# A change to a kernel

A Trainium2 kernel in raw Bass. Each change is traced through the code before it is run; then its result is given, and at the end why.

## The inputs

From the reference program:

~~~python
D_MODEL = 1024
BATCH = 1
SEQ = 512
DEPTH = 2
N_MIXERS = 2
N_MLA_LAYERS = (DEPTH + N_MIXERS - 1) // N_MIXERS
N_RNN_LAYERS = DEPTH // N_MIXERS
N_HEADS = 16
Q_LORA = 384
KV_LORA = 256
QK_NOPE = 64
QK_ROPE = 32
QK_HEAD = QK_NOPE + QK_ROPE
V_HEAD = 64
ROPE_THETA = 10000.0
Q_BLOCK = 128
D_RNN = D_MODEL
RNN_BLOCKS = 4
RNN_BW = D_RNN // RNN_BLOCKS
CONV_W = 4
LRU_C = 8.0
N_EXPERTS = 32
N_GROUPS = 8
EXPERTS_PER_GROUP = N_EXPERTS // N_GROUPS
TOP_K = 2
D_EXPERT = 512
MOE_BLOCK = 128
EPS = 1e-6
kernel_name = "hybrid_mla_rglru_grouped_moe_adaln"
~~~

The reference program's inputs, by name, type and shape:

~~~text
x: float32 [1, 512, 1024]
c: float32 [1, 1024]
positions: int32 [1, 512]
norm_mix: float32 [2, 1024]
norm_ffn: float32 [2, 1024]
w_ada: float32 [2, 1024, 6144]
b_ada: float32 [2, 6144]
mla_w_in: float32 [1, 1024, 672]
mla_q_a_norm: float32 [1, 384]
mla_kv_a_norm: float32 [1, 256]
mla_w_q_b: float32 [1, 384, 1536]
mla_w_kv_b: float32 [1, 256, 2048]
mla_q_norm: float32 [1, 96]
mla_k_norm: float32 [1, 96]
mla_w_o: float32 [1, 1024, 1024]
rnn_w_in: float32 [1, 1024, 2048]
rnn_conv_w: float32 [1, 4, 1024]
rnn_conv_b: float32 [1, 1024]
rnn_lam_f: float32 [1, 1024]
rnn_w_rf: float32 [1, 4, 256, 256]
rnn_b_rf: float32 [1, 1024]
rnn_w_if: float32 [1, 4, 256, 256]
rnn_b_if: float32 [1, 1024]
rnn_lam_b: float32 [1, 1024]
rnn_w_rb: float32 [1, 4, 256, 256]
rnn_b_rb: float32 [1, 1024]
rnn_w_ib: float32 [1, 4, 256, 256]
rnn_b_ib: float32 [1, 1024]
rnn_w_o: float32 [1, 1024, 1024]
w_router: float32 [1024, 32]
router_bias: float32 [32]
moe_w_gu: float32 [2, 32, 1024, 1024]
moe_w_dn: float32 [2, 32, 512, 1024]
~~~

## The kernel

This version passes the check below. Parts that the changes do not touch are left out, as marked.

~~~python
from contextlib import ExitStack
import numpy as np
import concourse.bass as bass
from concourse import mybir
P = 128
F32 = mybir.dt.float32
I32 = mybir.dt.int32
ALU = mybir.AluOpType
ACT = mybir.ActivationFunctionType
AX = mybir.AxisListType
D = 1024
SEQ = 512
KT = D // P
TT = SEQ // P
HALF = 512
# ... lines 16 to 29 left out
PI_IN = 3.1415925
_p0 = float(np.floor(TWO_PI * 2 ** 7) / 2 ** 7)
_p1 = float(np.floor((TWO_PI - _p0) * 2 ** 18) / 2 ** 18)
PI_PARTS = (_p0, _p1, TWO_PI - _p0 - _p1)
# ... lines 34 to 39 stand in the diff
QD = D // TILES
QF = FE // TILES
HEAVY = 20
TRIPLE = 9
# ... lines 44 to 52 left out
BLOCKS = [(o, j) for o in RUN for j in range(CAP[o])]
NB = len(BLOCKS)
NU = NB // TILES
assert sorted(RUN) == list(range(NE)) and NB == NU * TILES == sum(CAP)
assert max(column(o, j) for o, j in BLOCKS) < OVCOL
assert len({column(o, j) for o, j in BLOCKS}) == NB
# ... lines 59 to 62 left out
PLACE = {_o: _n for _n, _o in enumerate(ORDER)}
RING = 3
IN_SLOT = [len(range(_s, NE, RING)) for _s in range(RING)]
LAST = {_o: max(n for n, b in enumerate(BLOCKS) if b[0] == _o) for _o in ORDER}
PLACED = (NB - 2, NB - 1)
SCATTERS = [len([n for n in range(NB) if n % 4 == r and n not in PLACED]) for r in range(4)]
# ... lines 69 to 82 left out
STAGES = {}
# ... lines 84 to 86 left out
    STAGES[name] = len(OWNER)
# ... lines 88 to 140 left out
def before_in_bank(g):
    return max((n for n in range(g) if BANK[n] == BANK[g]), default=-1)
# ... lines 143 to 145 left out
def trunk(nc, x, c, positions, norm_mix, norm_ffn, w_ada, b_ada, mla_w_in, mla_q_a_norm, mla_kv_a_norm,
# ... lines 147 to 150 left out
    with ctx:
        def sb(name, shape, dt=F32):
            return ctx.enter_context(nc.sbuf_tensor(name, shape, dt))
        def sem(name):
            return ctx.enter_context(nc.semaphore(name))
        ps = ctx.enter_context(nc.psum_tensor("ps", [P, 8, HALF], F32))
# ... lines 157 to 163 left out
        x_tok = sb("x_tok", [P, TT, D])
        gate_bc = sb("gate_bc", [P, 2, D])
        ident = sb("ident", [P, P])
        ones = sb("ones", [P, P])
        before = sb("before", [P, P])
# ... lines 169 to 183 left out
        std = sb("std", [P, TT])
        rstd = sb("rstd", [P, TT])
        eps = sb("eps", [P, 1])
# ... lines 187 to 280 left out
        xn_rnn = view(arena, 10240, TT, D)
# ... lines 282 to 321 left out
        yo = view(arena, 16384, 4, QD)
# ... lines 323 to 325 left out
        y_tiles = view(ring_gu1, 0, TT, 2 * D)
        no_rows = view(mla_big, TT * NE, QD)
        last_token = mla_small[:, 508:510]
        last_hot = view(arena, 13312, 2, SEQ)
# ... lines 330 to 332 left out
        S = {}
        for name in (
                "x_in", "c_in", "rows_in", "misc_in", "brow_in", "gate_biased", "pool_const", "mrow_set", "mrow_in", "c_ready", "ada_in0", "ada_in1",
                "ada_in2", "ada_in3", "cols_made", "ffn_in", "more_pe", "more_pool",
                "ada_used", "unit", "a_free", "d_free", "dve_order", "act_order", "pool_order", "pool_step", "cols_set",
                "mod_ready", "resid_ready", "ss_ready", "rstd_ready", "xn_ready", "w_in_in", "w_qb_in", "w_kvb_in",
# ... lines 339 to 345 stand in the diff
                "stage_in2", "stage_used", "acc1_zero", "acc1_bias", "y_in0", "y_in1", "y_in2", "y_in3", "ov_done", "out_done", "zero_set", "zeroed", "last_hot_ready",
                "wx_in", "wg_in", "wr_in", "xc_ready", "gz_ready", "gs_ready", "gelu_ready", "t_ready", "p_ready1", "rc_ready", "st_ready",
                "y_ready", "lam_abs", "lam_exp"):
            S[name] = ctx.enter_context(nc.semaphore(name))
        OV = [{n: ctx.enter_context(nc.semaphore(f"more{l}_{n}")) for n in (
            "w_in", "idx", "gathered", "xT_made", "xT_ready", "gu_done", "sil", "hmid", "hmidT",
            "dn_done", "yo", "scattered")} for l in range(2)]
        block = ctx.enter_context(nc.Block())
        def bank(g):
            return ps[:, BANK[g], :]
        def chunk(u, k):
            return slice(k, D, KT) if u else slice(k * P, (k + 1) * P)
        def counts(value):
            return not (isinstance(value, int) and value <= 0)
        def emptied(g):
            who, n = evacuated(g)
            return S["a_free" if who == "A" else "d_free"], n
# ... lines 363 to 370 left out
            def then(ins):
                n[0] += 1
                ins.then_inc(S[name], 1)
                eng.wait_ge(S[name], n[0])
            return then
        def at(i):
            return slice(i, i + 1) if isinstance(i, int) else bass.ds(i, 1)
        NORM_XN = (xn_mla, xn_moe, xn_rnn, xn_moe)
# ... lines 379 to 407 left out
        def _(sp):
# ... lines 409 to 417 left out
            sp.dma_start(x_tok[:, :, :], x[0].rearrange("(i p) d -> p i d", p=P)).then_inc(S["x_in"], 16)
# ... lines 419 to 442 left out
            for l in range(2):
                if l == 0:
# ... lines 445 to 471 left out
                    sp.wait_ge(S["cond_saved"], 16 * TILES)
                    sp.dma_start(gu_halves[1], gu_rows(l, 2)[:, KT * HALF:KT * D]).then_inc(S["gu_in2"], 16)
                    sp.dma_start(DN[2].rearrange("p k n -> p (k n)"), dn_rows(l, 2)).then_inc(S["dn_in2"], 16)
                else:
                    sp.wait_ge(S["resid_ready"], 2 * TT)
# ... lines 477 to 503 left out
                sp.wait_ge(S["order_ready"], l + 1)
# ... lines 505 to 516 left out
                            sp.dma_start(GU[0].rearrange("p k n -> p (k n)"), gu_rows(l, e)).then_inc(o["w_in"], 16)
                            sp.dma_start(DN[0].rearrange("p k n -> p (k n)"), dn_rows(l, e)).then_inc(o["w_in"], 16)
                sp.wait_ge(S["more_pe"], l + 1)
                for n in range(MORE_PLACE + RING, NE):
# ... lines 521 to 527 stand in the diff
                    sp.wait_ge(S["dn_done"], gone(NE - RING, l))
# ... lines 529 to 536 stand in the diff
        def _(pool):
            then = in_order(pool, "pool_order")
            g = nc.gpsimd
            g.memset(mrows[:, :], 1.0).then_inc(S["mrow_set"], 1)
            then(g.memset(ident[:, :], 0.0))
            then(g.memset(ones[:, :], 1.0))
            then(g.affine_select(out=ident[:, :], in_=ident[:, :], compare_op=ALU.not_equal, fill=1.0, base=0,
                                 pattern=[[-1, P]], channel_multiplier=1))
            then(g.affine_select(out=before[:, :], in_=ones[:, :], compare_op=ALU.is_gt, fill=0.0, base=0,
                                 pattern=[[1, P]], channel_multiplier=-1))
            def iota(t, pattern, base, cm):
                then(g.iota(t, pattern=pattern, base=base, channel_multiplier=cm,
# ... lines 549 to 553 left out
            iota(row_id[:, :], [[0, TILES], [1, ROWS]], 0, 0)
# ... lines 555 to 559 left out
            for q in range(TILES):
                then(g.memset(pquart[q * ROWS:(q + 1) * ROWS, :], float(q)))
            for n in range(RH):
                then(g.memset(inv_freq[:, n:n + 1], float(np.float32(10000.0 ** (-n / RH)))))
            g.memset(eps[:, :], EPS).then_inc(S["pool_const"], 1)
# ... lines 565 to 591 left out
            for l in range(2):
# ... lines 593 to 613 left out
                def scatter(n):
                    col = column(*BLOCKS[n])
                    pool.wait_ge(S["yo_ready"], NB * l + n + 1)
# ... lines 617 to 633 left out
                with pool.Fori(0, MAX_EXTRA // GROUP) as group:
                    with pool.If(n_more > group * GROUP):
                        with pool.Fori(group * GROUP, group * GROUP + GROUP) as u:
                            g.tensor_copy(idx_in[0:ROWS, :], tok_idx[0:ROWS, bass.ds(u + OVCOL, 1)]).then_inc(o["idx"], 1)
# ... lines 638 to 643 left out
                            pool.wait_ge(o["yo"], u + 1)
# ... lines 645 to 651 left out
                pool.wait_ge(S["scattered0"], 16 * (NB // 4 * l + MORE_UNIT + 1))
# ... lines 653 to 667 left out
        def _(pe):
            mm, tr = nc.tensor.matmul, nc.tensor.transpose
# ... lines 670 to 674 left out
            tr(bank(g)[:, 0:NVROW], vrows[:, :], ident[0:NVROW, 0:NVROW]).then_inc(S["unit"], 1)
            tr(bank(g + 1)[:, 0:48], brows[:, :], ident[0:48, 0:48]).then_inc(S["unit"], 1)
            tr(bank(g + 2)[:, 0:7], mrows[:, :], ident[0:7, 0:7]).then_inc(S["unit"], 1)
# ... lines 678 to 682 left out
            def norm_transposes(u, ks=range(KT)):
                xn = NORM_XN[u]
                for k in ks:
                    g = STAGES[f"norm{u}"] + k
                    if before_in_bank(g) >= 0:
                        pe.wait_ge(*emptied(before_in_bank(g)))
# ... lines 689 to 693 left out
            def shift_logits(l):
                g = STAGES[f"shift{l}"]
                pe.wait_ge(*emptied(before_in_bank(g)))
                pe.wait_ge(S["route_ready"], l + 1)
                mm(bank(g)[:, 0:NE], ones[:, :], shift_sum, start=True, stop=True).then_inc(S["unit"], 1)
            def tile_transposed(l, i):
                pe.wait_ge(S["resid_ready"], 8 * l + i + 1)
# ... lines 701 to 732 left out
                    tile_logits(l, TT - 2).then_inc(S["unit"], 1)
                    tile_transposed(l, TT - 1)
                    fold_logits(l, 0, range(TT - 1))
                    tile_logits(l, TT - 1).then_inc(S["unit"], 1)
# ... lines 737 to 757 left out
            def lat_tile(i):
                for hf, width in enumerate((HALF, LAT - HALF)):
                    g = STAGES[f"lat{i}"] + hf
                    pe.wait_ge(*emptied(before_in_bank(g)))
# ... lines 762 to 767 left out
            def lat_transposes(i):
                for last_unit in last_of(f"lat{i}", 2):
                    pe.wait_ge(*emptied(last_unit))
                for part, chunks in enumerate((range(0, 3), range(3, 5))):
                    g = STAGES[f"latT{i}"] + part
                    pe.wait_ge(*emptied(before_in_bank(g)))
# ... lines 774 to 776 left out
            def q_tile(i):
                pe.wait_ge(*emptied(STAGES[f"latT{i}"]))
                for n in range(3):
                    g = STAGES[f"q{i}"] + n
                    pe.wait_ge(*emptied(before_in_bank(g)))
# ... lines 782 to 791 left out
            for n in range(2):
                g = STAGES["ffncols0"] + n
                pe.wait_ge(*emptied(before_in_bank(g)))
# ... lines 795 to 804 left out
            def kv_unit(n, i):
                g = STAGES["kv"] + 4 * n + i
                pe.wait_ge(*emptied(before_in_bank(g)))
# ... lines 808 to 813 left out
            def gate_row(n):
                g = STAGES["gate0"] + n
                pe.wait_ge(*emptied(before_in_bank(g)))
# ... lines 817 to 907 left out
            def conditioning_rows():
                pe.wait_ge(S["stage_used"], 6 * KT)
                for n in range(3):
                    g = STAGES["cond1"] + n
                    pe.wait_ge(*emptied(before_in_bank(g)))
                    for s_ in range(TILES):
                        ch, hf = divmod(TILES * n + s_, 2)
                        last = mm(bank(g)[s_ * ROWS:(s_ + 1) * ROWS, :], ones[:, 0:ROWS],
                                  acc1[ch][:, hf * HALF:(hf + 1) * HALF], start=True, stop=True)
                    last.then_inc(S["unit"], 1)
# ... lines 918 to 925 stand in the diff
                                pe.wait_ge(*emptied(before_in_bank(g)))
                            last = tr(bank(g)[:, i * P:(i + 1) * P], xn_rnn[:, i, chunk(1, k)], ident[:, :])
                            if i == TT - 1:
                                last.then_inc(S["unit"], 1)
                    def channels(name, b, w, w_sem):
                        pe.wait_ge(S[w_sem], 16 * (b + 1))
                        for m in range(2):
                            g = STAGES[f"{name}{b}"] + m
                            if before_in_bank(g) >= 0:
                                pe.wait_ge(*emptied(before_in_bank(g)))
                            for k in range(KT):
                                if name == "xb" and b == 0 and m == 0:
                                    pe.wait_ge(*emptied(STAGES["norm2"] + k))
                                last = mm(bank(g), w[:, k, m * P:(m + 1) * P], hT[:, k, :],
# ... lines 940 to 942 left out
                    for b in range(NBLK):
# ... lines 944 to 948 left out
                        for n in range(8):
                            mat, m = divmod(n, 2)
                            g = STAGES[f"rg{b}"] + n
                            if before_in_bank(g) >= 0:
                                pe.wait_ge(*emptied(before_in_bank(g)))
                            for k in range(2):
                                last = mm(bank(g), w_rg[:, 2 * mat + k, m * P:(m + 1) * P], xc_[b % 2][:, k, :],
# ... lines 956 to 960 left out
                    for ks in (range(ready), range(ready, KT)):
                        if ks[0]:
                            pe.wait_ge(S["y_ready"], NBLK)
                        for n in range(2 * TT):
                            i, hf = divmod(n, 2)
                            g = STAGES[f"proj1_{n}"]
                            if ks[0] == 0:
                                pe.wait_ge(*emptied(before_in_bank(g)))
# ... lines 969 to 974 left out
                pe.wait_ge(S["chosen_ready"], l + 1)
                g = STAGES[f"rank{l}"]
                for n in range(2):
                    pe.wait_ge(*emptied(before_in_bank(g + n)))
# ... lines 979 to 982 left out
                pe.wait_ge(S["pre_ready"], l + 1)
                mm(bank(g)[:, 0:NE], ones[:, :], chosen_sums[:, 3, 0:NE], start=True, stop=True).then_inc(S["unit"], 1)
                mm(later, ones[:, :], chosen_sums[:, 0:TT - 1, 0:NE], start=False, stop=True).then_inc(S["unit"], 1)
                def pick_rows(t, hf):
                    g = picked_bank(l, t, hf)
                    pe.wait_ge(*emptied(before_in_bank(g)))
                    for i in range(TT):
                        pe.wait_ge(S["picks_ready"], 2 * TT * l + TT * t + i + 1)
# ... lines 991 to 1008 left out
                def slots_products():
                    g = STAGES[f"slots{l}"]
                    pe.wait_ge(*emptied(before_in_bank(g)))
                    for n in range(2 * TT):
                        pe.wait_ge(S["hot_ready"], 2 * TT * l + n + 1)
# ... lines 1014 to 1021 left out
                base = NB * l
# ... lines 1023 to 1030 left out
                def gate_up(pb, rows, w, ks):
                    for k in ks:
                        pair = w[:, k, :].rearrange("p (two s f) -> p two s f", two=2, s=TILES)
# ... lines 1034 to 1043 left out
                def block_down(n):
                    o, j = BLOCKS[n]
                    place = PLACE[o]
                    pe.wait_ge(S["hmidT_ready"], base + n + 1)
                    if j == 0:
                        pe.wait_ge(S[f"dn_in{place % RING}"], dn_landed(place, l))
                    if base + n >= 2:
                        pe.wait_ge(S["yo_ready"], base + n - 1)
# ... lines 1052 to 1054 left out
                def more_blocks():
# ... lines 1056 to 1058 left out
                    with pe.Fori(0, MAX_EXTRA // GROUP) as group:
                        with pe.If(n_more > group * GROUP):
                            with pe.Fori(group * GROUP, group * GROUP + GROUP) as u:
# ... lines 1062 to 1067 left out
                                gate_up(2, xgT[:, MORE_SET, :, 0:ROWS], GU[0], range(KT)).then_inc(o["gu_done"], 1)
                                pe.wait_ge(o["hmidT"], u + 1)
                                down(5, hmidT[:, 0, :], DN[0]).then_inc(o["dn_done"], 1)
                                pe.wait_ge(o["yo"], u + 1)
                    pe.sem_inc(S["more_pe"], 1)
                pe.sem_inc(OV[l]["dn_done"], 1)
                for n in range(NB):
# ... lines 1075 to 1077 left out
                    if n == MORE_BLOCK + 1:
                        block_down(n - 1)
                        pe.wait_ge(S["yo_ready"], base + n)
# ... lines 1081 to 1089 left out
                    if base + n >= 2:
                        pe.wait_ge(S["hmid_ready"], base + n - 1)
                    mine_rows = xgT[:, t % 2, :, q * ROWS:(q + 1) * ROWS]
# ... lines 1093 to 1096 left out
                    if n == TILES - 1:
                        slots_products()
                        pick_rows(1, 1)
# ... lines 1100 to 1117 stand in the diff
            A = nc.scalar.activation
            act.wait_ge(S["c_in"], 16)
            A(c_act[:, :], c_raw[:, :], ACT.Silu).then_inc(S["c_ready"], 1)
# ... lines 1121 to 1133 left out
            for n, src in enumerate((mla_q_norm, mla_k_norm)):
# ... lines 1135 to 1142 left out
            def rms_stats(u):
                xn = NORM_XN[u]
                for i in range(TT):
                    if u == 0:
                        act.wait_ge(S["x_in"], 16)
                    else:
                        act.wait_ge(S["resid_ready"], 4 * (u - 1) + i + 1)
                    last = A(xn[:, i, :], x_tok[:, i, :], ACT.Square, accum_out=ss[:, i:i + 1])
                then(last)
                A(std[:, :], ss[:, :], ACT.Sqrt, bias=eps[:, :], scale=1.0 / D).then_inc(S["ss_ready"], 1)
# ... lines 1153 to 1160 left out
            for i in range(TT):
                A(xn_mla[:, i, :], x_tok[:, i, :], ACT.Copy, scale=rstd[:, i:i + 1]).then_inc(S["xn_ready"], 1)
            modulated(0)
            def latT_out(i):
                g = STAGES[f"latT{i}"]
                act.wait_ge(S["unit"], g + 1)
                for ch in range(3):
                    last = A(latT[:, ch, i * P:(i + 1) * P], bank(g)[:, ch * P:(ch + 1) * P], ACT.Copy,
                             scale=mcols[:, ch:ch + 1])
# ... lines 1170 to 1174 left out
            def q_tile_out(i):
                act.wait_ge(S["lat_scaled"], i + 1)
                g = STAGES[f"q{i}"]
                for n in range(3):
                    act.wait_ge(S["unit"], g + n + 1)
                    A(q_flat[:, (3 * i + n) * HALF:(3 * i + n + 1) * HALF], bank(g + n), ACT.Copy,
                      scale=lat_r[:, 0, i:i + 1]).then_inc(S["a_free"], 1)
                act.wait_ge(S["a_free"], evacuated(g + 2)[1])
                head_squares(i, sq_tmp[:, i % 2, :], q_flat[:, i * H * QK:(i + 1) * H * QK])
            for i in range(TT):
                g = STAGES[f"lat{i}"]
                act.wait_ge(S["unit"], g + 1)
                A(lat[:, i, 0:HALF], bank(g), ACT.Copy).then_inc(S["a_free"], 1)
# ... lines 1188 to 1196 left out
                if i == 1:
# ... lines 1198 to 1200 left out
                    A(lam_t[:, 1, :], lam_t[:, 0, :], ACT.Exp, scale=-1.0).then_inc(S["lam_exp"], 1)
# ... lines 1202 to 1209 left out
            def kv_out(n, i):
# ... lines 1211 to 1214 left out
                A(part, bank(g).rearrange("p (h d) -> p h d", h=H // 2), ACT.Copy,
                  scale=lat_r[:, 1, i:i + 1]).then_inc(S["a_free"], 1)
# ... lines 1217 to 1223 left out
            for n in range(3):
                for i in range(TT):
                    kv_out(n, i)
                if n == 0:
# ... lines 1228 to 1231 left out
                    A(rq, rq, ACT.Sqrt, bias=eps[:, :], scale=1.0 / QK).then_inc(S["qk_std"], 1)
# ... lines 1233 to 1236 left out
            def q_out(h, hb):
                act.wait_ge(S["qkT_made"], h + 1)
                A(qT[0:QK, hb, :], ps[0:QK, 0, :], ACT.Copy, scale=q_gain[0:QK, :]).then_inc(S["qT_ready"], 1)
            def head_step(it, p, last_pair=False, tail=False):
                s = it * 8 + p
                if p % 2 == 1 and not (isinstance(s, int) and (s < 3 or s >= NSTEP + 3)):
# ... lines 1243 to 1246 left out
                    A(probsT[:, hb, :, qt * P:(qt + 1) * P], ps[:, 6, :].rearrange("p (a b) -> p a b", a=TT), ACT.Copy
                      ).then_inc(S["pT_a"], 1)
                if not tail:
# ... lines 1250 to 1256 left out
                    A(probs[p % 4], ps[:, 2 + p % 4, :], ACT.Exp, bias=nmax[:, p % 4:p % 4 + 1],
                      accum_out=rsum[:, p:p + 1]).then_inc(S["p_ready"], 1)
                if p == (3 if tail else 4) and counts(it):
                    act.wait_ge(S["spread_done"], it)
                    A(oT[:, at(it - 1), :].rearrange("p o q -> p (o q)"), ps[:, 0, :], ACT.Copy).then_inc(S["spread_out"], 1)
# ... lines 1262 to 1272 left out
            for p in range(8):
                head_step(H // 2 - 1, p, last_pair=True)
            for p in range(4):
# ... lines 1276 to 1294 stand in the diff
                            act.wait_ge(S["y_ready"], b - 1)
                        for m, g in mine(f"gate_r{b}", 2, "A"):
                            act.wait_ge(S["unit"], g + 1)
                            A(gate_[b % 2][:, m, :], bank(g), ACT.Copy).then_inc(S["a_free"], 1)
                        act.wait_ge(S["gz_ready"], b + 1)
                        A(gtmp, gtmp, ACT.Sigmoid, scale=GELU_SCALE).then_inc(S["gs_ready"], 1)
# ... lines 1301 to 1311 left out
                        for dr in range(2):
                            for m in range(2):
                                last = A(t_s[:, dr * 2 + m, :], r_s[:, dr * 2 + m, :], ACT.Tanh,
                                         scale=lam_c[:, dr, 2 * b + m:2 * b + m + 1])
                        last.then_inc(S["t_ready"], 1)
                        for dr in range(2):
                            for m in range(2):
                                last = A(r_s[:, dr * 2 + m, :], r_s[:, dr * 2 + m, :], ACT.Exp,
                                         scale=lam_m2[:, dr, 2 * b + m:2 * b + m + 1])
# ... lines 1321 to 1324 left out
                        A(t_s, t_s, ACT.Sqrt).then_inc(S["st_ready"], 1)
                def root(i):
                    act.wait_ge(S["resid_ready"], 8 * l + i + 1)
                    then(A(xn_moe[:, i, :], x_tok[:, i, :], ACT.Square, accum_out=ss[:, i:i + 1]))
                    A(std[:, i:i + 1], ss[:, i:i + 1], ACT.Sqrt, bias=eps[:, :], scale=1.0 / D).then_inc(S["std_ready"], 1)
                def tile_out(i):
                    for part, g in mine(f"tile{l}_{i}", 2, "A"):
                        act.wait_ge(S["unit"], g + 1)
                        A(xT[:, i % 2, part * HALF:(part + 1) * HALF], bank(g), ACT.Copy).then_inc(S["a_free"], 1)
                def rows_saved(i):
                    act.wait_ge(S["rstd_ready"], TT * l + i + 2)
                    A(xn_moe[:, i, :], x_tok[:, i, :], ACT.Copy, scale=rstd[:, i:i + 1]).then_inc(S["xn_ready"], 1)
# ... lines 1337 to 1340 left out
                A(shift_bc, bank(g)[:, 0:NE], ACT.Copy).then_inc(S["a_free"], 1)
                for i in range(TT):
                    if i == TT - 1:
                        g = STAGES[f"logits{l}_0"]
                        act.wait_ge(S["unit"], g + 1)
                        A(lgT[:, 0:(TT - 1) * P], bank(g)[:, 0:(TT - 1) * P], ACT.Copy).then_inc(S["a_free"], 1)
# ... lines 1347 to 1350 left out
                A(scores.rearrange("p i e -> p (i e)"), scores.rearrange("p i e -> p (i e)"), ACT.Sigmoid
                  ).then_inc(S["scores_ready"], 1)
                if l == 0:
                    for n, g in mine("cond1", 3, "A"):
                        act.wait_ge(S["unit"], g + 1)
                        A(cond_rows[:, n, :], bank(g), ACT.Copy).then_inc(S["a_free"], 1)
                    act.wait_ge(S["a_free"], evacuated(STAGES["cond1"] + 2)[1])
                    by_tile = cond_dram.rearrange("(n s) c -> s n c", s=TILES)
                    for s_ in range(TILES):
                        act.dma_start(by_tile[s_:s_ + 1], cond_rows[s_ * ROWS:s_ * ROWS + 1, :, :]
                                      ).then_inc(S["cond_saved"], 16)
                base = NB * l
                u = 2 * l + 1
                def rows_out(t):
                    act.wait_ge(S["xT_made"], NU * l + t + 1)
                    if t >= 2:
                        act.wait_ge(S["gu_done"], base + TILES * (t - 1))
                    for k in range(4):
                        last = A(xgT[:, t % 2, k, :], ps[:, 0, k * P:(k + 1) * P], ACT.Identity,
                                 scale=scale_col[:, u, k:k + 1], bias=shift_col[:, u, k:k + 1])
                    last.then_inc(S["xT_a"], 1)
                def picks_out(t, hf):
                    g = picked_bank(l, t, hf)
                    act.wait_ge(S["unit"], g + 1)
                    A(picked_rows[t][:, hf * HALF:(hf + 1) * HALF], bank(g), ACT.Copy).then_inc(S["a_free"], 1)
                act.wait_ge(S["xn_saved1"], 16 * (l + 1))
                picks_out(0, 0)
                act.wait_ge(S["xn_saved2"], 16 * (l + 1))
                rows_out(0)
                picks_out(1, 0)
                def conditioning_in():
                    act.wait_ge(S["cond_saved"], 16 * TILES)
                    chunk_of = lambda ch: cond_dram[2 * ch:2 * ch + 2, :].rearrange("h c -> (h c)")
                    act.dma_start(shift_col[:, 3, :], chunk_of(3).rearrange("(p k) -> p k", k=KT)).then_inc(S["cond_in"], 16)
                    act.dma_start(scale_col[:, 3, :], chunk_of(4).rearrange("(p k) -> p k", k=KT)).then_inc(S["cond_in"], 16)
                    act.dma_start(gate_bc[:, 0, :], chunk_of(2).partition_broadcast(P)).then_inc(S["cond_in"], 16)
                    for s_ in range(TILES):
                        part = slice(s_ * ROWS, (s_ + 1) * ROWS)
                        act.dma_start(gate_bc[part, 1, QD:2 * QD],
                                      chunk_of(5)[s_ * QD:(s_ + 1) * QD].partition_broadcast(ROWS)
                                      ).then_inc(S["cond_in"], 16)
                    act.dma_start(shift_col[:, 2, :], chunk_of(0).rearrange("(p k) -> p k", k=KT)).then_inc(S["cond_in"], 16)
                    act.dma_start(scale_col[:, 2, :], chunk_of(1).rearrange("(p k) -> p k", k=KT)).then_inc(S["cond_in"], 16)
                def more_blocks():
                    o = OV[l]
                    act.wait_ge(S["more_ready"], l + 1)
                    act.wait_ge(S["dn_done"], base + MORE_BLOCK + 1)
                    n_more = act.value_load(more_i[0:1, 31:32], min_val=0, max_val=MAX_EXTRA)
                    with act.Fori(0, MAX_EXTRA // GROUP) as group:
                        with act.If(n_more > group * GROUP):
                            with act.Fori(group * GROUP, group * GROUP + GROUP) as ub:
                                act.wait_ge(o["xT_made"], ub + 1)
                                for k in range(KT):
                                    last = A(xgT[:, MORE_SET, k, :], ps[:, k // 4, (k % 4) * P:(k % 4 + 1) * P], ACT.Identity,
                                             scale=scale_col[:, u, k:k + 1], bias=shift_col[:, u, k:k + 1])
                                last.then_inc(o["xT_ready"], 1)
                                act.wait_ge(o["gu_done"], ub + 1)
                                A(hsil[:, 0, :], ps[:, 2, 0:QF], ACT.Silu).then_inc(o["sil"], 1)
                for n in range(NB):
# ... lines 1410 to 1418 left out
                    act.wait_ge(S["gu_done"], base + n + 1)
                    if base + n >= 2:
                        act.wait_ge(S["hmid_ready"], base + n - 1)
                    A(hsil[:, n % 2, :], ps[:, 2 + n % 2, 0:QF], ACT.Silu).then_inc(S["sil_ready"], 1)
        @block.vector
        def _(dve):
# ... lines 1425 to 1471 left out
                v.tensor_copy(dst[:, :], bank(g)[:, 0:width]).then_inc(S["d_free"], 1)
# ... lines 1473 to 1505 left out
                v.tensor_copy(lat[:, i, HALF:LAT], bank(g)[:, 0:LAT - HALF]).then_inc(S["d_free"], 1)
# ... lines 1507 to 1588 left out
            v.reciprocal(rq, rq).then_inc(S["rope_done"], 1)
# ... lines 1590 to 1597 left out
            def rk_inverse(n):
                group = rk[:, :, 8 * n:8 * n + 8]
                dve.wait_ge(S["qk_std"], n + 2)
                v.reciprocal(group, group).then_inc(S["rope_done"], 1)
# ... lines 1602 to 1612 left out
                    v.tensor_copy(gate_bc[:, 0, n * HALF:(n + 1) * HALF], bank(g)).then_inc(S["d_free"], 1)
# ... lines 1614 to 1629 left out
            def head_step(it, p, last_pair=False, tail=False, rows_late=False):
# ... lines 1631 to 1651 left out
                if p == (3 if tail else 5) and counts(it):
                    dve.wait_ge(S["pv_done"], it)
                    dve.wait_ge(S["spread_out"], it)
                    pair = oT[:, at(it - 1), :].rearrange("p o q -> p (o q)")
                    v.tensor_tensor(pair, ps[:, 7, :], pair, ALU.mult).then_inc(S["o_done"], 1)
# ... lines 1657 to 1679 left out
            then(v.reciprocal(z, z))
# ... lines 1681 to 1690 left out
            def route_weights(l):
# ... lines 1692 to 1694 left out
                if l == 0:
                    v.tensor_reduce(folder, ident.rearrange("p (s e) -> p e s", s=TILES), AX.X, ALU.add)
                per_k = lambda t: t.rearrange("p (k o) -> p k o", o=1).to_broadcast([P, KT, NE])
                v.tensor_tensor(w_route, router_w[:, :, :], per_k(scale_col[:, u, :]), ALU.mult)
                then(v.tensor_tensor(w_shift, router_w[:, :, :], per_k(shift_col[:, u, :]), ALU.mult))
                v.tensor_reduce(shift_sum, w_shift.rearrange("p k e -> p e k"), AX.X, ALU.add
                                ).then_inc(S["route_ready"], 1)
# ... lines 1702 to 1710 stand in the diff
                v.tensor_copy(xT[:, i % 2, HALF:2 * HALF], bank(g)).then_inc(S["d_free"], 1)
            def logits_out(l):
                def scores_of(part, tiles):
# ... lines 1714 to 1716 left out
                    for i in tiles:
                        last = v.scalar_tensor_tensor(out=scores[:, i, :], in0=bank(g)[:, i * NE:(i + 1) * NE],
                                                      scalar=rstd[:, i:i + 1], in1=shift_bc, op0=ALU.mult, op1=ALU.add)
# ... lines 1720 to 1724 left out
                v.tensor_copy(lgT[:, (TT - 1) * P:SEQ], bank(g)[:, (TT - 1) * P:SEQ]).then_inc(S["d_free"], 1)
                scores_of(1, range(TT - 1, TT))
            def residual(l):
                if l == 0:
                    dve.wait_ge(S["acc1_bias"], 48)
                for i in range(TT):
                    for hf in range(2):
# ... lines 1732 to 1739 left out
                        part = slice(hf * HALF, (hf + 1) * HALF)
                        dve.wait_ge(S["unit"], g + 1)
                        v.tensor_tensor(prod[:, hf, :], bank(g), gate_bc[:, 0, part], ALU.mult
                                        ).then_inc(S["d_free"], 1)
                        dve.wait_ge(S["d_free"], evacuated(g)[1])
                        ins = v.tensor_tensor(x_tok[:, i, part], x_tok[:, i, part], prod[:, hf, :], ALU.add)
# ... lines 1746 to 1756 stand in the diff
                    then(v.memset(xb_pad[:, :, pad - 1:pad], 0.0))
                    def convolution(b):
                        xc = xc_[b % 2]
# ... lines 1760 to 1765 left out
                            v.tensor_copy(xb_pad[:, m, 2:2 + SEQ], bank(g)).then_inc(S["d_free"], 1)
# ... lines 1767 to 1782 left out
                    for b in range(NBLK):
# ... lines 1784 to 1787 left out
                        for dr in range(2):
                            part = slice(2 * dr, 2 * dr + 2)
# ... lines 1790 to 1821 left out
                base = NB * l
                u = 2 * l + 1
                def rows_out(t):
                    dve.wait_ge(S["xT_made"], NU * l + t + 1)
                    if t >= 2:
                        dve.wait_ge(S["gu_done"], base + TILES * (t - 1))
# ... lines 1828 to 1832 left out
                def down_out(n):
# ... lines 1834 to 1836 left out
                    dve.wait_ge(S["dn_done"], base + n + 1)
                    v.scalar_tensor_tensor(out=yo[:, n % 4, :], in0=ps[:, 5 + n % 2, 0:QD], scalar=wtab[:, col:col + 1],
                                           in1=gate_bc[:, 1, l * QD:(l + 1) * QD], op0=ALU.mult, op1=ALU.mult
                                           ).then_inc(S["yo_ready"], 1)
                def hmid_out(n):
                    dve.wait_ge(S["sil_ready"], base + n + 1)
                    v.tensor_tensor(hmid[:, n % 2, :], hsil[:, n % 2, :], ps[:, 2 + n % 2, QF:2 * QF], ALU.mult
                                    ).then_inc(S["hmid_ready"], 1)
                    if base + n >= 2:
                        dve.wait_ge(S["dn_done"], base + n - 1)
                    dve.wait_ge(S["hmid_ready"], base + n + 1)
# ... lines 1848 to 1850 left out
                dve.wait_ge(S["scores_ready"], l + 1)
# ... lines 1852 to 1874 left out
                dve.wait_ge(S["xn_saved0"], 16 * (l + 1))
# ... lines 1876 to 1879 left out
                v.tensor_tensor(chosen[:, :, :], one1, one2, ALU.add).then_inc(S["chosen_ready"], 1)
                dve.wait_ge(S["chosen_ready"], l + 1)
                then(v.tensor_tensor(chosen_sums[:, 1, 0:NE], chosen[:, 0, :], chosen[:, 1, :], ALU.add))
                then(v.tensor_tensor(chosen_sums[:, 2, 0:NE], chosen_sums[:, 1, 0:NE], chosen[:, 2, :], ALU.add))
                v.tensor_tensor(chosen_sums[:, 3, 0:NE], chosen_sums[:, 2, 0:NE], chosen[:, 3, :], ALU.add
                                ).then_inc(S["pre_ready"], 1)
# ... lines 1886 to 1890 left out
                def picks_hot(t):
                    for i in range(TT):
# ... lines 1893 to 1896 left out
                        ins.then_inc(S["picks_ready"], 1)
# ... lines 1898 to 1901 left out
                v.tensor_copy(cnt, bank(g)[:, 0:NE]).then_inc(S["d_free"], 1)
# ... lines 1903 to 1911 left out
                dve.wait_ge(S["xn_saved3"], 16 * (l + 1))
# ... lines 1913 to 1915 left out
                dve.wait_ge(S["xn_saved1"], 16 * (l + 1))
                g = STAGES[f"picks{l}_0"] + 1
                dve.wait_ge(S["unit"], g + 1)
                v.tensor_copy(picked_rows[0][:, HALF:2 * HALF], bank(g)).then_inc(S["d_free"], 1)
# ... lines 1920 to 1922 left out
                v.tensor_copy(order_i[0:NE, :], ord_f[0:NE, NE:NE + 1]).then_inc(S["order_ready"], 1)
# ... lines 1924 to 1927 left out
                dve.wait_ge(S["xn_saved2"], 16 * (l + 1))
# ... lines 1929 to 1964 left out
                def hots(ns):
                    for n in ns:
# ... lines 1967 to 1969 left out
                        v.tensor_scalar(hot_col[:, n, NCOL:2 * NCOL], col_id[:, 0:NCOL], col8[:, n:n + 1], wt8[:, n:n + 1],
                                        ALU.is_equal, ALU.mult).then_inc(S["hot_ready"], 1)
# ... lines 1972 to 1998 left out
                def conditioning_set():
                    dve.wait_ge(S["cond_in"], 16 * (5 + TILES))
# ... lines 2001 to 2004 left out
                def more_blocks():
                    o = OV[l]
                    dve.wait_ge(S["more_ready"], l + 1)
                    dve.wait_ge(S["scattered0"], 16 * (NB // 4 * l + MORE_UNIT + 1))
                    n_more = dve.value_load(more_i[0:1, 31:32], min_val=0, max_val=MAX_EXTRA)
                    with dve.Fori(0, MAX_EXTRA // GROUP) as group:
                        with dve.If(n_more > group * GROUP):
                            with dve.Fori(group * GROUP, group * GROUP + GROUP) as ub:
                                dve.wait_ge(o["sil"], ub + 1)
                                v.tensor_tensor(hmid[:, 0, :], hsil[:, 0, :], ps[:, 2, QF:2 * QF], ALU.mult
# ... lines 2015 to 2019 left out
                                v.scalar_tensor_tensor(out=yo[:, 0, :], in0=ps[:, 5, 0:QD],
                                                       scalar=wtab[:, bass.ds(ub + OVCOL, 1)],
                                                       in1=gate_bc[:, 1, l * QD:(l + 1) * QD], op0=ALU.mult, op1=ALU.mult
                                                       ).then_inc(o["yo"], 1)
# ... lines 2024 to 2031 stand in the diff
                        more_blocks()
                    if n == TILES:
                        down_out(n - 1)
# ... lines 2035 to 2041 left out
                    if n == NB - TILES:
                        for b, at_block in enumerate(PLACED):
                            c_ = column(*BLOCKS[at_block])
                            then(v.tensor_copy(last_token[:, b:b + 1], tok_idx[:, c_:c_ + 1]))
                            for i in range(TT):
                                ins = v.tensor_scalar(last_hot[:, b, i * P:(i + 1) * P], col_id[:, :], float(i * P),
                                                      last_token[:, b:b + 1], ALU.add, ALU.is_equal)
                            ins.then_inc(S["last_hot_ready"], 1)
                    if n == NB - 1:
                        down_out(n - 1)
                    if n >= TILES:
# ... lines 2053 to 2070 stand in the diff
        'mla_w_q_b', 'mla_w_kv_b', 'mla_q_norm', 'mla_k_norm', 'mla_w_o', 'rnn_w_in', 'rnn_conv_w', 'rnn_conv_b',
        'rnn_lam_f', 'rnn_w_rf', 'rnn_b_rf', 'rnn_w_if', 'rnn_b_if', 'rnn_lam_b', 'rnn_w_rb', 'rnn_b_rb', 'rnn_w_ib',
        'rnn_b_ib', 'rnn_w_o', 'w_router', 'router_bias', 'moe_w_gu', 'moe_w_dn']
_OUTS = [((1, 512, 1024), 'float32')]
def kernel(**inputs):
# ... lines 2076 to 2085 left out
    for i, (shape, dtype) in enumerate(_OUTS):
# ... lines 2087 to 2092 left out
~~~

## The check

Each version is built for the chip and then run in the instruction-level simulator with its race detector on. The run must end, and the outputs must be finite and agree with the reference within bounds. A version can fail by a data race, a semaphore race, a deadlock, NaN or inf, wrong values, a read of memory that it has not written, or a refusal by the build. The simulator fills memory that was never written with NaN and refuses most reads of bytes that still belong to an earlier tile. The race detector takes semaphore waits and drains, with what follows from them, as order. Queue order serves between TensorE's matmuls and transposes, except in the row-tile case below; on another engine it does not order a compute instruction's write after an earlier compute instruction's read, whatever the distance. It also counts as data races, when nothing orders them, two engines on one PSUM bank and 32-partition quadrant, reads included; two matmuls from different row tiles of one tiling mode into one bank and quadrant; and two Pool instructions in which different Q7 cores both read or both write the same 16 partitions, the cores being counted from each operand's start partition. A wait on an engine's compute instruction covers its earlier compute instructions. Most reads of SBUF or PSUM bytes last written under another tensor's name are refused, padding included.

## Change 1, to the kernel above

~~~diff
--- before.py
+++ after.py
@@ -34,6 +34,7 @@
 LRU_C = 8.0
 MAX_EXTRA = 28
 GROUP = 4
+PAIRED = (0, 2, 1, 3)
 SKIP = 1 << 20
 ROWS = 32
 TILES = P // ROWS
@@ -339,7 +340,7 @@
                 "w_o_in", "angle_ready", "trig_ready", "lat_stat", "lat_scaled", "sq_ready", "sq_used", "qk_var",
                 "qk_std", "rope_done", "qkn_ready", "qkT_made", "qT_ready", "kT_ready", "s_ready", "nmax_ready",
                 "p_ready", "spread_done", "spread_out", "pT_made", "pT_a", "pT_d", "pv_done", "rrec_ready", "o_done", "router_in",
-                "scores_ready", "route_ready", "pre_ready", "picks_ready", "std_ready", "mix_std", "mix_rstd", "mix_a", "mix_d", "cond_saved", "cond_in", "chosen_ready", "order_ready", "hot_ready", "xn_saved0", "xn_saved1", "xn_saved2", "xn_saved3",
+                "scores_ready", "route_ready", "pre_ready", "picks_ready", "std_ready", "mix_std", "mix_rstd", "mix_rows", "y_summed", "cond_saved", "cond_in", "chosen_ready", "order_ready", "hot_ready", "xn_saved0", "xn_saved1", "xn_saved2", "xn_saved3",
                 "slots_ready", "more_ready", "xg_clear", "gathered0", "gathered1", "scattered0",
                 "scattered1", "scattered2", "scattered3", "gu_in0", "gu_in1", "gu_in2", "dn_in0", "dn_in1", "dn_in2", "gu_done", "dn_done", "xT_made",
                 "xT_a", "xT_d", "sil_ready", "hmid_ready", "hmidT_ready", "yo_ready", "stage_in0", "stage_in1",
@@ -521,7 +522,7 @@
                     load_expert(n)
                 sp.wait_ge(S["gu_done"], gone(NE - 2, l))
                 sp.wait_ge(S["ov_done"], l + 1)
-                for i in range(TT):
+                for i in PAIRED:
                     sp.dma_start(y_tiles[:, i, :], y_rows[i]).then_inc(S[f"y_in{i}"], 16)
                 if l == 0:
                     sp.wait_ge(S["gu_done"], gone(NE - RING, l))
@@ -529,8 +530,8 @@
                     load_xb(0)
                     load_gt(0)
                     load_rg(0)
-            for i in range(TT):
-                sp.wait_ge(S["resid_ready"], 3 * TT + i + 1)
+            for n, i in enumerate(PAIRED):
+                sp.wait_ge(S["resid_ready"], 3 * TT + n + 1)
                 sp.dma_start(out_rows[i], x_tok[:, i, :]).then_inc(S["out_done"], 16)
             sp.wait_ge(S["out_done"], 16 * TT)
         @block.gpsimd
@@ -918,8 +919,8 @@
             conditioning_rows()
             for l in range(2):
                 if l == 1:
-                    for i in range(TT):
-                        pe.wait_ge(S["mix_a" if i < 2 else "mix_d"], i % 2 + 1)
+                    for n, i in enumerate(PAIRED):
+                        pe.wait_ge(S["mix_rows"], n + 1)
                         for k in range(KT):
                             g = STAGES["norm2"] + k
                             if i == 0:
@@ -1100,18 +1101,28 @@
                     if not block_first(n):
                         block_down(n - 1)
                 block_down(NB - 1)
-                pe.wait_ge(S["last_hot_ready"], 2 * (l + 1))
-                pe.wait_ge(S["yo_ready"], base + NB)
-                for bk in range(8):
-                    pe.wait_ge(*emptied(before_in_bank(STAGES[f"last{l}"] + bk)))
-                for i in range(TT):
-                    for b, n in enumerate(PLACED):
-                        for q in range(TILES):
-                            part = slice(q * ROWS, (q + 1) * ROWS)
-                            last = mm(ps[:, TILES * (i % 2) + q, (i // 2) * QD:(i // 2 + 1) * QD],
-                                      last_hot[part, b, i * P:(i + 1) * P], yo[part, n % 4, :],
-                                      start=(b == 0), stop=(b == 1))
-                    last.then_inc(S["unit"], 2)
+                for pair in range(2):
+                    pe.wait_ge(S[f"y_in{pair}"], 16 * (l + 1))
+                    pe.wait_ge(S[f"y_in{pair + 2}"], 16 * (l + 1))
+                    if pair:
+                        pe.wait_ge(S["last_hot_ready"], 2 * (l + 1))
+                        pe.wait_ge(S["yo_ready"], base + NB)
+                    for q in range(TILES):
+                        bk = TILES * pair + q
+                        pe.wait_ge(*emptied(before_in_bank(STAGES[f"last{l}"] + bk)))
+                        last = mm(ps[:, bk, :].rearrange("p (i d) -> p i d", i=2), ident[:, :],
+                                  y_tiles[:, pair:TT:2, D + q * QD:D + (q + 1) * QD], start=True, stop=False)
+                    last.then_inc(S["y_summed"], 1)
+                for pair in range(2):
+                    pe.wait_ge(S["y_summed"], 2 * l + pair + 1)
+                    for i in (pair, pair + 2):
+                        for b, n in enumerate(PLACED):
+                            for q in range(TILES):
+                                part = slice(q * ROWS, (q + 1) * ROWS)
+                                last = mm(ps[:, TILES * pair + q, (i // 2) * QD:(i // 2 + 1) * QD],
+                                          last_hot[part, b, i * P:(i + 1) * P], yo[part, n % 4, :],
+                                          start=False, stop=(b == 1 and i > pair))
+                    last.then_inc(S["unit"], 4)
         @block.scalar
         def _(act):
             then = in_order(act, "act_order")
@@ -1276,19 +1287,11 @@
                 head_step(H // 2, p, tail=True)
             for l in range(2):
                 if l == 1:
-                    def mix_root(i):
-                        act.wait_ge(S["resid_ready"], TT + i + 1)
+                    then(A(std[:, 0:1], eps[:, :], ACT.Sqrt))
+                    for n, i in enumerate(PAIRED):
+                        act.wait_ge(S["resid_ready"], TT + n + 1)
                         then(A(xn_rnn[:, i, :], x_tok[:, i, :], ACT.Square, accum_out=ss[:, i:i + 1]))
                         A(std[:, i:i + 1], ss[:, i:i + 1], ACT.Sqrt, bias=eps[:, :], scale=1.0 / D).then_inc(S["mix_std"], 1)
-                    def mix_rows(i):
-                        act.wait_ge(S["mix_rstd"], i + 1)
-                        A(xn_rnn[:, i, :], x_tok[:, i, :], ACT.Copy, scale=rstd[:, i:i + 1]).then_inc(S["mix_a"], 1)
-                    mix_root(0)
-                    mix_root(1)
-                    mix_rows(0)
-                    mix_root(2)
-                    mix_rows(1)
-                    mix_root(3)
                     modulated(2)
                     for b in range(NBLK):
                         if counts(b - 1):
@@ -1702,9 +1705,6 @@
             def inverse_root(l, i):
                 dve.wait_ge(S["std_ready"], TT * l + i + 1)
                 v.reciprocal(rstd[:, i:i + 1], std[:, i:i + 1]).then_inc(S["rstd_ready"], 1)
-            def mix_inverse(i):
-                dve.wait_ge(S["mix_std"], i + 1)
-                v.reciprocal(rstd[:, i:i + 1], std[:, i:i + 1]).then_inc(S["mix_rstd"], 1)
             def tile_out(l, i):
                 (_, g), = mine(f"tile{l}_{i}", 2, "D")
                 dve.wait_ge(S["unit"], g + 1)
@@ -1746,11 +1746,12 @@
                     ins.then_inc(S["resid_ready"], 1)
             for l in range(2):
                 if l == 1:
-                    for i in (2, 3):
-                        mix_inverse(i)
-                        dve.wait_ge(S["mix_rstd"], i + 1)
+                    for n, i in enumerate(PAIRED):
+                        dve.wait_ge(S["mix_std"], n + 1)
+                        v.reciprocal(rstd[:, i:i + 1], std[:, i:i + 1]).then_inc(S["mix_rstd"], 1)
+                        dve.wait_ge(S["mix_rstd"], n + 1)
                         v.tensor_scalar(xn_rnn[:, i, :], x_tok[:, i, :], rstd[:, i:i + 1], None, ALU.mult
-                                        ).then_inc(S["mix_d"], 1)
+                                        ).then_inc(S["mix_rows"], 1)
                     modulated(2)
                     dve.wait_ge(S["unit"], STAGES["norm2"] + 8)
                     then(v.memset(xb_pad[:, :, 0:2], 0.0))
@@ -2024,8 +2025,7 @@
                     dve.wait_ge(S["more_pool"], l + 1)
                 def y_added(i):
                     dve.wait_ge(S[f"y_in{i}"], 16 * (l + 1))
-                    for choice in range(2):
-                        then(v.tensor_tensor(x_tok[:, i, :], x_tok[:, i, :], y_tiles[:, i, choice * D:(choice + 1) * D], ALU.add))
+                    then(v.tensor_tensor(x_tok[:, i, :], x_tok[:, i, :], y_tiles[:, i, 0:D], ALU.add))
                 for n in range(NB):
                     if n == MORE_BLOCK + 1:
                         down_out(n - 1)
@@ -2053,18 +2053,15 @@
                         hmid_out(n)
                     if n not in (0, TILES, MORE_BLOCK + 1, NB - 1):
                         down_out(n - 1)
-                y_added(0)
+                y_added(PAIRED[0])
                 down_out(NB - 1)
-                y_added(1)
-                y_added(2)
-                y_added(3)
-                for i in range(TT):
-                    dve.wait_ge(S["unit"], STAGES[f"last{l}"] + 8)
+                for i in PAIRED[1:]:
+                    y_added(i)
+                for i in PAIRED:
+                    dve.wait_ge(S["unit"], STAGES[f"last{l}"] + 4 * (i % 2 + 1))
                     by_quarter = x_tok[:, i, :].rearrange("p (q d) -> p q d", q=TILES)
                     v.tensor_tensor(by_quarter, by_quarter, ps[:, TILES * (i % 2):TILES * (i % 2 + 1), (i // 2) * QD:(i // 2 + 1) * QD],
                                     ALU.add).then_inc(S["resid_ready"], 1)
-                    if l == 0 and 0 < i < TT - 1:
-                        mix_inverse(i - 1)
                 dve.wait_ge(S["resid_ready"], TT * (2 * l + 2))
                 dve.sem_inc(S["d_free"], 8)
 _INS = ['x', 'c', 'positions', 'norm_mix', 'norm_ffn', 'w_ada', 'b_ada', 'mla_w_in', 'mla_q_a_norm', 'mla_kv_a_norm',
~~~

### Trace

1. The hunks in order.
- `PAIRED = (0, 2, 1, 3)` is added.
- Semaphores `mix_a` and `mix_d` leave the list; `mix_rows` and `y_summed` enter.
- SP loads `y_tiles` in PAIRED order, and stores the output in PAIRED order on `resid_ready` 3*TT+n+1.
- PE's norm2 transposes visit `xn_rnn` tiles in PAIRED order on `mix_rows`.
- PE's tail writes the second `y_tiles` half through `ident` into banks 0-3, then 4-7. It then adds the PLACED products with `start=False`; `unit` rises by 4 twice.
- ACT gains a Sqrt into `std[:, 0:1]`, keeps the squares and roots, and loses the row scaling.
- `mix_inverse` goes; DVE does all four inverses and scalings.
- `y_added` adds only columns 0:D. The last additions follow PAIRED, waiting for `last`+4 or +8.

2. Semaphore budget and leftovers. Two names leave and two enter, so the number is equal. All printed uses of `mix_a`, `mix_d` and `mix_inverse` are removed: PE's wait, ACT's `mix_rows`, DVE's loop and the call after the residual. No printed wait on them is left.

3. Order of `resid_ready`. Layer 0's tail gives values 5, 6, 7, 8 for tiles 0, 2, 1, 3. ACT waits for `TT + n + 1`, which is 5, 6, 7, 8, for the same tiles. In layer 1 the values are 13 to 16 and SP waits for `3 * TT + n + 1`, again in PAIRED order. `residual(l)` still runs in natural order, matching `8 * l + i + 1`. SP's `2 * TT` wants all of them. These agree.

4. New PE operands. For pair 1, `y_tiles[:, pair:TT:2, D + q * QD:...]` takes tiles 1 and 3, 256 columns each: [128, 2, 256]. The output, one bank viewed as `p (i d)` with i=2, is [128, 2, 256] too, 512 fp32 and one bank. `ident` is [128, 128]. Bank 4*pair+q, columns (i//2)*256, is exactly where tile i, quarter q is later read: i=0 or 1 in the first half, i=2 or 3 in the second. The identity product returns the tile itself. It multiplies the other rows by zero, so they must be finite; the older code added those same bytes to the output, and `y_in{i}` is awaited.

5. Do the written bits serve the sum? The identity matmul has `start=True`, clears the bank and sets bits on all 512 columns in all four quadrants. The Trainium skill's PSUM page says a matmul without `first_mm` adds where the bit is set. All later products are `start=False`, so i=0 and i=2 both add without clearing each other. The last in each bank has b=1 and i>pair, hence `stop=True`. The old pair of starts per bank is gone. The sum is y choice 1 plus both placed blocks.

6. Row tiles. A product for quarter q reads partitions 32q to 32q+31 and writes only bank 4*pair+q. Thus one bank meets only one 32-row tile, with b=0 and b=1 in order. The full-array identity matmul into that bank comes before; does queue order have to serve across modes? No: `pe.wait_ge(S["y_summed"], 2 * l + pair + 1)` stands between. The increment sits on q=3, covering q=0 to 2. Values 1, 2 in layer 0 and 3, 4 in layer 1 match.

7. Pair 0 now writes banks 0-3 before waiting for `yo_ready`. Who may still read them? Banks 2 and 3 hold gate/up outputs, read by `hmid_out` and by the Silu. `block_down(NB - 1)` on PE waits for `hmidT_ready` base+NB, and `hmid_out` waits `hmid_ready` base+n+1 before what follows, itself after `sil_ready`. Both readers of the last two blocks are done. Banks 0 and 1 hold gathered transposes, read by `rows_out`; their result `xgT` feeds the gate/up of the last unit, whose DVE hidden result is complete by that same chain. The exact `xT_a`/`xT_d` waits are left out. Stage users are met by `emptied(before_in_bank(...))`, provided that the left-out BANK table gives `last` banks 0 to 7 in order, as its indexing supposes.

8. Banks 4-7 include 5 and 6, the down outputs. For pair 1 the `yo_ready` base+NB and `last_hot_ready` waits precede the writes, and `down_out(NB - 1)` read its bank by then. Those waits also precede every placed product, pair 0's included, since PE passes them in order.

9. Deadlock? PE's pair 0 needs `y_in0` and `y_in2`, which follow `ov_done`. The scatters exclude blocks NB-2 and NB-1, and DVE has issued `down_out` for the rest before `y_added(0)`. DVE's `y_added(0)` needs no PE tail work; `down_out(NB - 1)` follows it, giving PE its `yo_ready`. Nothing closes a ring.

10. `unit`: two increments of 4 make the same 8. DVE at i=0 and 2 waits for `last`+4, reached only after all of pair 0; at i=1 and 3 for +8. DVE reads banks 0-3 while PE writes 4-7, so no bank is shared. `dve.sem_inc(S["d_free"], 8)` still follows the `resid_ready` wait.

11. The early ACT start. At `resid_ready` 5, PE may still be reading `last_hot` and `yo` for pair 1. `xn_rnn` covers arena 10240 to 14336; `last_hot` covers 13312 to 14336, exactly tile 3. ACT's Square writes tile 0 at 10240-11264, tile 2 at 12288-13312, tile 1 at 11264-12288: none touches `last_hot`. Tile 3 waits for `resid_ready` 8, which follows `unit` last+8 and all PE reads. `yo` at 16384 lies outside. This overlap is tight but closes by PAIRED ending in 3.

12. `y_tiles` is now read by PE too. Who overwrites ring_gu1 next? SP's layer 1 loads start after `resid_ready` 2*TT, which follows `unit`+8 and so the identity reads. `load_xb(0)`, `load_gt(0)` and `load_rg(0)` come earlier; their destinations are left out, but they also ran beside DVE's reads of the whole of `y_tiles`, choice 1 included, in the code that passes.

13. ACT's added Sqrt writes `std[:, 0:1]`. The earlier reader is DVE's `inverse_root(0, 0)`; ACT waits `rstd_ready` in `rows_saved`, and its layer 0 waits on later DVE results also cover it. `eps` was filled long before. `then` orders it before the next write of `std`. Each Square is waited on before the root reads `ss`.

14. DVE's new loop: `mix_std` n+1 orders the Square's scratch write before the row write; `mix_rstd` n+1 orders the scalar. `rstd` readers in ACT precede `mix_std` on ACT. PE waits for `mix_rows` n+1 in the same order; `i == 0` is the first trip, where bank waits sit, and `i == TT - 1` is the last, where `unit` rises. ACT waits only on `resid_ready`, so this chain ends.

15. Weighing: no fault found. The riskiest access is ACT's early Square into the arena beside `last_hot`, closed by `act.wait_ge(S["resid_ready"], TT + n + 1)` with tile 3 last. Next is pair 0's early write of banks 0-3, closed by the `hmidT_ready` wait. What remains is the unseen bank table and hidden waits. The forecast is a pass.

Verdict before the run: it passes the check (chance of passing: 86 in 100).

### Result

The version passed the check. It also gave the right result on a Trainium2 chip.

## Why change 1 passed

A near version failed with a data race:

~~~text
PsumBankConflict: PSUM bank conflict (core 0): PE WRITE(ps) and the earlier DVE READ(ps) both use PSUM bank 6, partitions 0-31, and nothing orders them: the earlier instruction is DVE instruction #762 and engine PE is only synchronized with DVE instructions through #760.
[cut]
~~~

From that version to this one (the hunks that bear on the fault; 9 others are left out):

~~~diff
--- before.py
+++ after.py
@@ -1104,4 +1105,7 @@
                     pe.wait_ge(S[f"y_in{pair}"], 16 * (l + 1))
                     pe.wait_ge(S[f"y_in{pair + 2}"], 16 * (l + 1))
+                    if pair:
+                        pe.wait_ge(S["last_hot_ready"], 2 * (l + 1))
+                        pe.wait_ge(S["yo_ready"], base + NB)
                     for q in range(TILES):
                         bk = TILES * pair + q
@@ -1110,6 +1114,4 @@
                                   y_tiles[:, pair:TT:2, D + q * QD:D + (q + 1) * QD], start=True, stop=False)
                     last.then_inc(S["y_summed"], 1)
-                pe.wait_ge(S["last_hot_ready"], 2 * (l + 1))
-                pe.wait_ge(S["yo_ready"], base + NB)
                 for pair in range(2):
                     pe.wait_ge(S["y_summed"], 2 * l + pair + 1)
~~~

The change lets PE fill PSUM banks before the last block has finished. The dangerous write is the pair 1 identity product: `bk = TILES * pair + q` gives banks 4 to 7, while `down_out(n)` reads `ps[:, 5 + n % 2, 0:QD]`. `NB` is a multiple of `TILES`, so `down_out(NB - 1)` reads bank 6. PE's own `block_down(NB - 1)` wrote it, and PE's order says nothing about DVE's later read. What holds is `if pair:` with `pe.wait_ge(S["yo_ready"], base + NB)`, since `down_out` increments `yo_ready` on that very read.

The near version issued both identity groups first and waited for `yo_ready` only after them. Its message reports a PE write and an earlier DVE read on bank 6, partitions 0-31, with PE synchronized through #760 but not #762. That read is likely `down_out(NB - 1)`; the message gives no source line. The rule, from the check and the PSUM page, is that two engines on one bank and quadrant need an order, reads included.

Pair 0 may start early because it uses banks 0 to 3. `block_down(NB - 1)` has already waited for `hmidT_ready`, behind the last readers of banks 2 and 3. All placed products still follow the wait, because both identity groups precede them. The accumulation holds too: one `start=True` per bank, then only `start=False`.

The trace in hindsight. The forecast was right. Step 8 decided it: it names banks 5 and 6 and the `yo_ready` wait before pair 1's writes. Step 14 has one false "only": "ACT waits only on `resid_ready`". The Square is wrapped in `then`, which also waits on `act_order`; that wait is on ACT's own instruction, so the chain still ends.

Step 15 ranks the `last_hot` overlap first and bank 0-3 next; the near run shows bank 6 as the place that breaks, though step 8 had closed it. Steps 7 and 12 rested partly on left-out lines: the `BANK` table, the `xT_a` and `xT_d` waits and the destinations of `load_xb(0)`, `load_gt(0)` and `load_rg(0)`. The pass settles these for the simulated run, and the chip gave the right result.

To carry over. When matmuls are moved ahead of a wait to start a PSUM sum early, list each bank they write and find the last reader on another engine. A bank whose reader finishes only at the moved wait must stay behind it.
